# A change to a kernel

A Trainium2 kernel in raw Bass. Each change is traced through the code before it is run; then its result is given, and at the end why.

## The inputs

From the reference program:

~~~python
D_MODEL = 1024
BATCH = 1
SEQ = 1024
DEPTH = 2
DEC_BATCH = 8
DEC_SEQ = 16
PAST_LEN = 128
CHUNK = 64
N_HEADS = 16
HEAD_DIM = D_MODEL // N_HEADS
N_A_LAYERS = DEPTH // 2
N_B_LAYERS = DEPTH - N_A_LAYERS
BAND_CHUNKS = 8
BAND_PAST = BAND_CHUNKS * CHUNK
REL_CLIP = 128
N_REL = 2 * REL_CLIP + 1
D_FF = ((8 * D_MODEL // 3 + 255) // 256) * 256
Q_BLOCK = 128
EPS = 1e-6
NEG_INF = -1e30
kernel_name = "fox_yoco_chunkband_stream_step"
_drawn_inputs = setup_inputs
def setup_inputs(seed: int = 0) -> dict:
    key = jax.random.key(seed)
    ks = jax.random.split(key, 24)
    f32 = jnp.float32
    d_in = D_MODEL ** -0.5
    b_len = min(BAND_PAST, PAST_LEN)
    nrm = lambda k, shape, s: jax.random.normal(k, shape, f32) * s
    return {
        "x_prompt": nrm(ks[0], (BATCH, SEQ, D_MODEL), 1.0),
        "x_sample": nrm(ks[1], (DEC_BATCH, DEC_SEQ, D_MODEL), 1.0),
        "cache_a_k": nrm(ks[2], (N_A_LAYERS, DEC_BATCH, PAST_LEN, N_HEADS, HEAD_DIM), 1.0),
        "cache_a_v": nrm(ks[3], (N_A_LAYERS, DEC_BATCH, PAST_LEN, N_HEADS, HEAD_DIM), 1.0),
        "cache_a_logf": jax.nn.log_sigmoid(3.0 + nrm(ks[4], (N_A_LAYERS, DEC_BATCH, PAST_LEN, N_HEADS), 1.0)),
        "cache_b_k": nrm(ks[5], (DEC_BATCH, b_len, N_HEADS, HEAD_DIM), 1.0),
        "cache_b_v": nrm(ks[6], (DEC_BATCH, b_len, N_HEADS, HEAD_DIM), 1.0),
        "g_attn": 1.0 + nrm(ks[7], (DEPTH, D_MODEL), 0.02),
        "w_a_in": nrm(ks[8], (N_A_LAYERS, D_MODEL, 3 * D_MODEL + N_HEADS), d_in),
        "b_a_f": 3.0 + nrm(ks[9], (N_A_LAYERS, N_HEADS), 0.5),
        "w_a_out": nrm(ks[10], (N_A_LAYERS, D_MODEL, D_MODEL), d_in),
        "w_b_q": nrm(ks[11], (N_B_LAYERS, D_MODEL, D_MODEL), d_in),
        "rel_bias": nrm(ks[12], (N_B_LAYERS, N_HEADS, N_REL), 0.5),
        "w_b_out": nrm(ks[13], (N_B_LAYERS, D_MODEL, D_MODEL), d_in),
        "g_kv": 1.0 + nrm(ks[14], (D_MODEL,), 0.02),
        "w_kv": nrm(ks[15], (D_MODEL, 2 * D_MODEL), d_in),
        "g_ffn": 1.0 + nrm(ks[16], (DEPTH, D_MODEL), 0.02),
        "w_gate_up": nrm(ks[17], (DEPTH, D_MODEL, 2 * D_FF), d_in),
        "w_down": nrm(ks[18], (DEPTH, D_FF, D_MODEL), D_FF ** -0.5),
        "g_final": 1.0 + nrm(ks[19], (D_MODEL,), 0.02),
    }
def setup_inputs(seed=0):
    import zlib
    import numpy as np
    out = dict(_drawn_inputs(seed))
    spreads = {}
    factors = {'g_attn': 2.803, 'g_kv': 2.877, 'g_ffn': 2.837, 'g_final': 2.835}
    for name, (base, spread) in spreads.items():
        noise = np.random.default_rng([zlib.crc32(name.encode()), seed]).standard_normal(out[name].shape)
        drawn = base * np.exp(spread * noise) if base else spread * noise
        out[name] = __import__('jax').numpy.asarray(drawn.astype(out[name].dtype))
    for name, factor in factors.items():
        out[name] = (out[name] * factor).astype(out[name].dtype)
    return out
~~~

## The kernel

This version passes the check below. Parts that the changes do not touch are left out, as marked.

~~~python
from contextlib import ExitStack
import math
import concourse.bass as bass
from concourse import mybir
F32 = mybir.dt.float32
F32R = mybir.dt.float32r
ALU = mybir.AluOpType
ACT = mybir.ActivationFunctionType
P = 128
D = 1024
KC = D // P
HEADS = 16
# ... lines 13 to 15 left out
NT = QT + 1
TOK = NT * P
STREAMS = 8
NEW = 16
CACHED = 128
KT = QT + STREAMS + 1
DFF = 2816
PIECES = 4
WC = 512
# ... lines 25 to 31 left out
TOEP = (BAND_TILES + 1) * P + P
H_AT = 16512
SPACE_AT = H_AT + 38656
SPACE = 43264
# ... lines 36 to 41 left out
class Phase:
    def __init__(self, nc, name):
        self.nc, self.name, self.ctx, self.sems = nc, name, ExitStack(), []
    def sem(self, what):
        self.sems.append(self.nc.alloc_semaphore(f"{self.name}_{what}"))
        return self.sems[-1]
    def sb(self, what, shape, dt=F32):
        return self.ctx.enter_context(self.nc.sbuf_tensor(f"{self.name}_{what}", shape, dt))
# ... lines 50 to 53 left out
    def __exit__(self, *e):
        if self.sems and not any(e):
            self.nc.clear_and_free_semaphores(self.sems)
            self.nc.all_engine_barrier()
        return self.ctx.__exit__(*e)
def setup_block(nc, ident, half, load_gains):
    with Phase(nc, "setup") as ph:
        made = ph.sem("made")
        with nc.Block() as block:
            @block.sync
            def _(sp):
                load_gains(sp)
            @block.gpsimd
            def _(pool):
                pool.memset(half[:], -0.5).then_inc(made, 1)
                pool.memset(ident[:], 0.0).then_inc(made, 1)
# ... lines 70 to 72 left out
def stream_mask(pool, one, out, made):
# ... lines 74 to 76 left out
    for view, width, fill in ((one[:], NEW, 1.0), (out[:, 0:STREAMS * CACHED], CACHED, 0.0),
                              (out[:, STREAMS * CACHED:], NEW, 0.0)):
        view = view.rearrange("p (b k) -> p b k", b=STREAMS)
        pool.affine_select(out=view, in_=view, compare_op=ALU.not_equal, fill=fill, base=0,
                           pattern=[[-1, STREAMS], [0, width]], channel_multiplier=1).then_inc(made, 1)
class Norm:
    def __init__(self, ph, h, ident, half, xh, xl, ptr, x_in=None):
        self.ph, self.h, self.ident, self.half = ph, h, ident, half
        self.xh, self.xl, self.ptr, self.x_in = xh, xl, ptr, x_in
        self.sq = ph.sb("sq", [P, D], mybir.dt.bfloat16)
        self.ss = ph.sb("ss", [P, NT])
        self.ms = ph.sb("ms", [P, NT])
        self.rs = ph.sb("rs", [P, NT])
        self.xn = ph.sb("xn", [P, 2, D])
        self.squared, self.mean_ready, self.rs_ready = ph.sem("squared"), ph.sem("mean_ready"), ph.sem("rs_ready")
        self.xn_ready, self.turned = ph.sem("xn_ready"), ph.sem("turned")
        self.high_ready, self.low_ready = ph.sem("high_ready"), ph.sem("low_ready")
    def squares(self, act, t):
        if self.x_in:
            act.wait_ge(self.x_in[t], 16)
        if t:
            act.wait_ge(self.squared, t)
        act.activation(self.sq[:], self.h[:, t, :], ACT.Square,
                       accum_out=self.ss[:, t:t + 1]).then_inc(self.squared, 1)
    def rsqrt(self, pool, t):
        pool.wait_ge(self.squared, t + 1)
        pool.tensor_scalar(self.ms[:, t:t + 1], self.ss[:, t:t + 1], 1.0 / D, EPS,
                           ALU.mult, ALU.add).then_inc(self.mean_ready, 1)
        pool.wait_ge(self.mean_ready, t + 1)
        pool.tensor_tensor(out=self.rs[:, t:t + 1], in0=self.ms[:, t:t + 1], in1=self.half[:],
                           op=ALU.pow).then_inc(self.rs_ready, 1)
    def scaled(self, dve, t):
        dve.wait_ge(self.rs_ready, t + 1)
        if t >= 2:
            dve.wait_ge(self.turned, 2 * (t - 1))
        dve.tensor_scalar(self.xn[:, t % 2, :], self.h[:, t, :], self.rs[:, t:t + 1], None,
                          ALU.mult).then_inc(self.xn_ready, 1)
    def turn(self, pe, t):
        pe.wait_ge(self.xn_ready, t + 1)
        if t:
            pe.wait_ge(self.low_ready, 2 * t)
        for half in range(2):
            for j in range(4):
                c = 4 * half + j
                last = pe.transpose(self.ptr[:, half, j * P:(j + 1) * P],
                                    self.xn[:, t % 2, c * P:(c + 1) * P], self.ident[:])
            last.then_inc(self.turned, 1)
    def views(self, half, t):
        cols = slice(t * P, (t + 1) * P)
        src = self.ptr[:, half, :].rearrange("p (c n) -> p c n", c=4)
        return self.xh[:, 4 * half:4 * half + 4, cols], self.xl[:, 4 * half:4 * half + 4, cols], src
    def high(self, act, t):
        for half in range(2):
            xh, _, src = self.views(half, t)
            act.wait_ge(self.turned, 2 * t + half + 1)
            act.activation(xh, src, ACT.Copy).then_inc(self.high_ready, 1)
    def low(self, dve, t):
        for half in range(2):
            xh, xl, src = self.views(half, t)
            dve.wait_ge(self.high_ready, 2 * t + half + 1)
            dve.tensor_tensor(xl, src, f32(xh), ALU.subtract).then_inc(self.low_ready, 1)
    def ready(self, pe, t):
        pe.wait_ge(self.low_ready, 2 * t + 2)
def split_high(act, high, raw, gain, c):
    if gain is None:
        return act.activation(high, raw, ACT.Copy)
    return act.activation(high, raw, ACT.Copy, scale=gain[:, c:c + 1])
def split_low(dve, low, raw, high, gain, c):
    if gain is None:
        return dve.tensor_tensor(low, raw, f32(high), ALU.subtract)
    return dve.scalar_tensor_tensor(low, raw, gain[:, c:c + 1], f32(high), ALU.mult, ALU.subtract)
def product(pe, out, xh, xl, wh, wl, first, last, joined=False):
# ... lines 149 to 160 stand in the diff
    SPAN = TOK // SPANS
# ... lines 162 to 168 stand in the diff
        return full + (t + 1 if (kinds[n] == "q") == queries else 0)
    def dmas_of(kind):
# ... lines 171 to 185 left out
    def chunks_of(eng, body):
        before = {k: [0] * len(v) for k, v in dmas_of("").items()}
        for n, kind in enumerate(kinds):
            per = dmas_of(kind)
            body(Chunk(n, kind, before))
            before = {k: [b + per[k][x] for x, b in enumerate(v)] for k, v in before.items()}
    with Phase(nc, name) as ph:
# ... lines 193 to 199 stand in the diff
            tl = pw.sb("tl", [P, NTS, WC])
            craw = pw.sb("craw", [P, NCS, WC])
            ch = pw.sb("ch", [P, NCS, WC])
# ... lines 203 to 212 stand in the diff
            stored = [pw.sem(f"stored{i}") for i in range(NS)]
            kt = pw.ps("kt", [P, WC])
            t_done, th_done, tl_done = pw.sem("t_done"), pw.sem("th_done"), pw.sem("tl_done")
            t_stored = [pw.sem(f"t_stored{i}") for i in range(NTS)]
            ct = pw.ps("ct", [P, WC])
            c_loaded = [pw.sem(f"c_loaded{i}") for i in range(NCS)]
            c_done, ch_done, cl_done = pw.sem("c_done"), pw.sem("ch_done"), pw.sem("cl_done")
            c_stored = [pw.sem(f"c_stored{i}") for i in range(NCS)]
            def chunk_high(act, n, between=None):
                if n:
                    act.wait_ge(raw_loaded, 16 * PIECES * n)
                elif gains_loaded:
                    act.wait_ge(*gains_loaded)
                for c in range(KC):
                    if n:
# ... lines 228 to 234 stand in the diff
                    if between and c == 1:
                        between()
            def chunk_low(dve, n, between=None):
                for c in range(KC):
                    dve.wait_ge(wh_ready, KC * n + c + 1)
                    split_low(dve, wl[:, c, :], wraw[:, c, :], wh[:, c, :], gain_of(n), c).then_inc(wl_ready, 1)
# ... lines 241 to 253 left out
            def multiply(pe, n, t):
                acc_free(pe, n, t)
                for c in range(KC):
# ... lines 257 to 262 left out
                    else:
                        rows = slice(t * P, (t + 1) * P)
                        last = product(pe, acc[:, t % 3, :], xh[:, c, rows], xl[:, c, rows],
                                       wh[:, c, :], wl[:, c, :], c == 0, c == KC - 1)
                    if t == tiles_of(kinds[n]) - 1 and c < KC - 1:
# ... lines 268 to 274 stand in the diff
            def query_low(dve, ck, t):
                dve.wait_ge(th_done, ck.before["halves"][0] + t + 1)
                dve.scalar_tensor_tensor(tl[:, t % NTS, 0:SPAN].bitcast(F32R), acc[:, t % 3, 0:SPAN], SCALE,
# ... lines 278 to 284 stand in the diff
                    here = sum(len(stage_stores(ck.kind, 0, u, None)) for u in range(t % NS, t, NS))
                wait(eng, stored[t % NS], 16 * (before + here))
                before = ck.before["turns"][0]
                wait(eng, t_done, before + (t - NS + 1 if ck.kind != "v" else 0))
                eng.activation(stage[:, t % NS, :], acc[:, t % 3, :], ACT.Copy,
# ... lines 290 to 302 left out
            def wait_turned_slot(eng, ck, t):
# ... lines 304 to 310 left out
                wait(eng, t_stored[t % NTS], 16 * (before + here))
# ... lines 312 to 338 left out
            def after_tile(eng, ck, t, turned_part, cached_part):
# ... lines 340 to 342 left out
                elif ck.kind == "k":
                    turned_part(eng, ck, t - 1)
                    cached_part(eng, ck, t - 1)
            with nc.Block() as block:
                @block.sync
# ... lines 348 to 356 stand in the diff
                        gates.load(nc, sp)
                    seen = {}
# ... lines 359 to 371 left out
                    def heads_stored():
                        for i in range(NTS):
                            sp.wait_ge(t_stored[i], 16 * totals["turned"][i])
                        for i in range(NCS):
                            sp.wait_ge(c_stored[i], 16 * totals["cached"][i])
# ... lines 377 to 381 left out
                    for n, kind in enumerate(kinds):
# ... lines 383 to 387 left out
                        for t in range(tiles_of(kind)):
                            if n + 1 < chunks and 1 <= t <= PIECES:
                                if t == 1:
                                    sp.wait_ge(wl_ready, KC * (n + 1))
                                part = slice((t - 1) * KC // PIECES, t * KC // PIECES)
# ... lines 393 to 404 left out
                            if kind == "k" and t:
# ... lines 406 to 410 left out
                                if u + NCS < STREAMS:
                                    sp.dma_start(craw[:, u % NCS, :], cached(i, u + NCS)).then_inc(c_loaded[u % NCS], 16)
# ... lines 413 to 420 left out
                            sp.wait_ge(stored[i], 16 * totals["stage"][i])
                @block.gpsimd
# ... lines 423 to 434 stand in the diff
                        for t in range(tiles_of(ck.kind)):
                            if first:
# ... lines 437 to 452 left out
                                    empty(act, ck, t)
                                after_tile(act, ck, t - 1 if first and t < NT - 1 else t, turned_high, cached_high)
# ... lines 455 to 462 stand in the diff
                        for t in range(tiles_of(ck.kind)):
                            if first:
# ... lines 465 to 483 left out
                def _(pe):
# ... lines 485 to 504 left out
class Gate:
    def __init__(self, ph, norm, ptr, ident, gain, sources, lf_p, lf_s, negcum, cq):
        self.xh, self.xl, self.ptr, self.ident, self.gain, self.sources = norm.xh, norm.xl, ptr, ident, gain, sources
        self.lf_p, self.lf_s, self.negcum, self.cq = lf_p, lf_s, negcum, cq
        self.wraw = ph.sb("g_wraw", [P, KC, HEADS])
        self.w2 = ph.sb("g_w2", [P, KC, 2 * HEADS], F32R)
        self.bf = ph.sb("g_bf", [2 * HEADS, 1])
        self.clf = ph.sb("g_clf", [P, STREAMS, HEADS])
        self.tri, self.trib = ph.sb("g_tri", [P, P]), ph.sb("g_trib", [P, P])
        self.zt, self.u, self.w, self.e = (ph.sb(f"g_{n}", [P, NT * HEADS]) for n in ("zt", "u", "w", "e"))
        self.lf = ph.sb("g_lf", [P, NT, HEADS])
        self.nlast = ph.sb("g_nlast", [HEADS, P])
        self.pg = ph.ps("g_pg", [P, WC])
        spare = norm.xn[:].rearrange("p a d -> p (a d)")
        self.z, self.ncum = spare[0:2 * HEADS, 0:TOK], spare[0:HEADS, 0:(KT - 1) * P]
        self.loaded, self.split, self.made = ph.sem("g_loaded"), ph.sem("g_split"), ph.sem("g_made")
        self.projected, self.biased = ph.sem("g_projected"), ph.sem("g_biased")
        self.turned, self.past_summed, self.summed = ph.sem("g_turned"), ph.sem("g_past_summed"), ph.sem("g_summed")
        self.exped, self.logged = ph.sem("g_exped"), ph.sem("g_logged")
        self.chain, self.past_done = ph.sem("g_chain"), ph.sem("g_past_done")
        self.cq_turned, self.cq_ready = ph.sem("g_cq_turned"), ph.sem("g_cq_ready")
        self.lf_stored, self.cum_stored = ph.sem("g_lf_stored"), ph.sem("g_cum_stored")
        self.steps = 0
    def load(self, nc, sp):
        wf, bf, clf = self.sources
        with nc.allow_non_contiguous_dma("small"):
            sp.dma_start(self.wraw[:], wf.rearrange("(c p) n -> p c n", p=P)).then_inc(self.loaded, 16)
            sp.dma_start(self.clf[:], clf.rearrange("b k h -> k b h")).then_inc(self.loaded, 16)
            sp.wait_ge(self.made, 1)
            sp.dma_start(self.bf[0:HEADS], bf.rearrange("(h o) -> h o", o=1)).then_inc(self.loaded, 16)
# ... lines 535 to 545 left out
    def act(self, act, n, t):
        if (n, t) == (0, 5):
            act.wait_ge(self.split, 1)
            act.activation(self.w2[:, :, 0:HEADS], self.wraw[:], ACT.Copy).then_inc(self.split, 1)
# ... lines 550 to 661 left out
class FirstHead:
    AT = SPACE_AT + 122880
    def __init__(self, nc, name, sem, ks_d, qh_d, ql_d, stores, negcum=None, toep=None):
        at = [self.AT]
        def take(what, shape, dt=F32):
            place = at[0]
            at[0] += 4 * math.prod(shape[1:])
            return nc.alloc_sbuf_tensor_at(f"{name}_{what}", shape, dt, offset=place)
        self.sources, self.negcum, self.toep, self.stores = (ks_d, qh_d, ql_d), negcum, toep, 16 * stores
        self.ks, self.q2 = take("ks0", [P, KT * P], F32R), take("q20", [P, 2, TOK], F32R)
        if negcum is not None:
            self.ncb, self.ncs = take("ncb0", [P, QT * P]), take("ncs0", [P, 2 * P])
        else:
            self.toe, self.toes = take("toe0", [P, TOEP - P]), take("toes0", [P, CACHED + NEW])
        self.end = at[0]
        self.kq_in, self.b_in, self.last_stored = sem(f"{name}_kq_in"), sem(f"{name}_b_in"), sem(f"{name}_last_stored")
    def load(self, sp):
        ks_d, qh_d, ql_d = self.sources
        sp.dma_start(f32(self.ks[:]), ks_d[0]).then_inc(self.kq_in, 16)
        sp.dma_start(f32(self.q2[:, 0, :]), qh_d[0]).then_inc(self.kq_in, 16)
        sp.dma_start(f32(self.q2[:, 1, :]), ql_d[0]).then_inc(self.kq_in, 16)
        if self.negcum is not None:
            load_sums(sp, self.negcum, 0, self.ncb, self.ncs, self.b_in)
# ... lines 685 to 690 stand in the diff
    def __init__(self, nc, name, sem, att_d):
        self.raw = [nc.alloc_sbuf_tensor_at(f"{name}_att{i}", [P, 2, KC, P], F32, offset=self.AT + 8 * KC * P * i)
                    for i in range(self.TILES)]
        self.att_d = att_d
        self.first_stored, self.late_stored = sem(f"{name}_first_stored"), sem(f"{name}_late_stored")
        self.att_in = [sem(f"{name}_att_in{i}") for i in range(self.TILES)]
    def load(self, sp):
        for n in range(self.TILES):
            for u in range(2):
                sp.dma_start(self.raw[n][:, u], self.att_d[u, :, n * P:(n + 1) * P].rearrange("(c p) n -> p c n", p=P)
                             ).then_inc(self.att_in[n], 16)
    def all_stored(self, eng):
        eng.wait_ge(self.late_stored, 32)
def load_sums(sp, negcum, hd, ncb, ncs, loaded):
    sp.dma_start(ncb[:], negcum[hd:hd + 1, 0:QT * P].to_broadcast([P, QT * P])).then_inc(loaded, 16)
    for x in range(STREAMS):
        at = QT * P + x * P
        sp.dma_start(ncs[x * NEW:(x + 1) * NEW, 0:P], negcum[hd:hd + 1, at:at + P].to_broadcast([NEW, P])
                     ).then_inc(loaded, 16)
    sp.dma_start(ncs[:, P:], negcum[hd:hd + 1, (KT - 1) * P:].to_broadcast([P, P])).then_inc(loaded, 16)
def attention_block(nc, name, ident, ks_d, qh_d, ql_d, v_parts, out_d, sums, next_w, first, then, cq=None, negcum=None,
                    toep=None):
    fox = negcum is not None
    S = QT
    UH = NT
    N = HEADS * UH
# ... lines 717 to 734 left out
    GROUPS_OF = []
# ... lines 736 to 765 left out
        for at, n, src in v_parts:
# ... lines 767 to 772 left out
    with Phase(nc, name) as ph:
        ph.sb("space", [P, SPACE - KC * WC])
        mneg = ph.sb("mneg", [P, PB])
        at = [SPACE_AT + 4 * KC * WC]
        def take(what, shape, dt=F32):
# ... lines 778 to 800 left out
        at[0] = first.end
# ... lines 802 to 812 left out
        score_ps = ph.ps("score", [P, 3 * WC])
# ... lines 814 to 845 left out
        with nc.Block() as block:
# ... lines 847 to 1030 left out
                def begun(hd):
                    r = begun_round[hd]
                    act.wait_ge(t_done, r + 1)
                    act.activation(half_st[:].rearrange("p (b x) -> p b x", b=STREAMS),
                                   tp[:, r % TB, 0:2 * P].rearrange("p (b u x) -> p b u x", b=STREAMS, u=2)[:, :, 0, :],
                                   ACT.Copy).then_inc(th_done, 1)
# ... lines 1037 to 1063 left out
                def begun(hd):
                    r = begun_round[hd]
                    dve.wait_ge(th_done, r + 1)
                    dve.tensor_tensor(whole_st[:].rearrange("p (b x) -> p b x", b=STREAMS),
                                      tp[:, r % TB, 0:2 * P].rearrange("p (b u x) -> p b u x", b=STREAMS, u=2)[:, :, 1, :],
                                      half_st[:].rearrange("p (b x) -> p b x", b=STREAMS), ALU.add).then_inc(tl_done, 1)
# ... lines 1070 to 1112 left out
            def _(pe):
# ... lines 1114 to 1123 left out
                def score(n):
# ... lines 1125 to 1188 left out
                for s in STEPS:
                    if turned_at(s) is not None:
# ... lines 1191 to 1200 stand in the diff
    def __init__(self, rel_ap, line, toep, sem):
        self.rel_ap, self.line, self.toep = rel_ap, line, toep
        self.loaded, self.made = sem("rel_loaded"), sem("row_made")
        self.line_stored, self.bias_stored = sem("line_stored"), sem("bias_stored")
    def lie(self, rb, row):
        self.rb, self.row = rb, row
    def load(self, sp):
        sp.dma_start(self.rb[:], self.rel_ap).then_inc(self.loaded, 16)
    def store(self, sp):
        sp.wait_ge(self.made, 2)
        sp.dma_start(self.line, self.row[:]).then_inc(self.line_stored, 16)
    def slide(self, sp):
        sp.wait_ge(self.line_stored, 16)
        sp.dma_start(self.toep[0], slid(self.line, P - 1, P, TOEP - P)).then_inc(self.bias_stored, 16)
        for b in range(STREAMS):
            sp.dma_start(self.toep[1][:, b * NEW:(b + 1) * NEW, :],
                         slid(self.line, 4 * P - 1, NEW, CACHED + NEW)).then_inc(self.bias_stored, 16)
    def all_stored(self, sp):
        sp.wait_ge(self.bias_stored, 16 * (1 + STREAMS))
    def act(self, act):
        far = TOEP - NREL
        act.wait_ge(self.loaded, 16)
# ... lines 1223 to 1225 left out
class Final:
    def __init__(self, ph, norm, h, g_ap, y_of, g, order):
        self.h, self.g_ap, self.y_of, self.norm = h, g_ap, y_of, norm
        self.g, self.order = g, order
        self.g_loaded, self.y_ready = ph.sem("g_final_loaded"), ph.sem("y_ready")
        self.stored = [ph.sem(f"y_stored{i}") for i in range(2)]
    def load(self, sp):
        sp.dma_start(self.g[:], self.g_ap.partition_broadcast(P)).then_inc(self.g_loaded, 16)
    def squares(self, act, n):
        t = self.order[n]
        act.wait_ge(self.norm.squared, NT + n)
        act.activation(self.norm.sq[:], self.h[:, t, :], ACT.Square,
                       accum_out=self.norm.ss[:, t:t + 1]).then_inc(self.norm.squared, 1)
    def rsqrt(self, pool, n):
        x, t = self.norm, self.order[n]
        pool.wait_ge(x.squared, NT + n + 1)
        pool.tensor_scalar(x.ms[:, t:t + 1], x.ss[:, t:t + 1], 1.0 / D, EPS,
                           ALU.mult, ALU.add).then_inc(x.mean_ready, 1)
        pool.wait_ge(x.mean_ready, NT + n + 1)
        pool.tensor_tensor(out=x.rs[:, t:t + 1], in0=x.ms[:, t:t + 1], in1=x.half[:],
                           op=ALU.pow).then_inc(x.rs_ready, 1)
    def scaled(self, dve, n):
        t = self.order[n]
        if n == 0:
            dve.wait_ge(self.g_loaded, 16)
        dve.wait_ge(self.norm.rs_ready, NT + n + 1)
        if n >= 2:
            dve.wait_ge(self.stored[n % 2], 16 * (n // 2))
        dve.scalar_tensor_tensor(self.norm.xn[:, n % 2, :], self.h[:, t, :], self.norm.rs[:, t:t + 1], self.g[:],
                                 ALU.mult, ALU.mult).then_inc(self.y_ready, 1)
    def store(self, sp, n):
        sp.wait_ge(self.y_ready, n + 1)
        sp.dma_start(self.y_of(self.order[n]), self.norm.xn[:, n % 2, :]).then_inc(self.stored[n % 2], 16)
# ... lines 1259 to 1261 left out
class Stats:
    def __init__(self, ph, half):
        self.half = half
# ... lines 1265 to 1271 stand in the diff
    K2 = KC // 2
    NB = 7
# ... lines 1274 to 1278 left out
    RAW = 3
    FC = FT // 2
# ... lines 1281 to 1290 left out
    FIRST_SUM = 2
    EARLY, ROOM = 4, 6
    TILES = (0, 1, 2, 3, 4, 5, 8, 6, 7)
# ... lines 1294 to 1307 left out
    def step(p, c):
        return FC * DOWN.index(p) + c
# ... lines 1310 to 1322 left out
    with Phase(nc, name) as ph:
# ... lines 1324 to 1326 left out
        at = [SPACE_AT]
        def take(what, shape, dt=F32, place=None):
# ... lines 1329 to 1331 left out
            if place is None:
                place = at[0]
# ... lines 1334 to 1341 left out
        at[0] = SPACE_AT
# ... lines 1343 to 1354 left out
        xn = take("xn", [P, 2, D])
        s3_first = take("s30", [P, K2, P])
        at[0] = raw_at
        raw = [take(f"raw{i}", [P, KC, 2, P]) for i in range(2)]
# ... lines 1359 to 1388 left out
        st.sq, st.xn = take("junk_last", [P, D], mybir.dt.bfloat16, place=block_at[0] + 12 * D), y_tiles
# ... lines 1390 to 1413 left out
        prod = ph.sem("prod")
# ... lines 1415 to 1424 left out
        s3_made, s2_made, s1_made, s4_made = (ph.sem(x) for x in ("s3_made", "s2_made", "s1_made", "s4_made"))
        dxh_ready, dxl_ready = ph.sem("dxh_ready"), ph.sem("dxl_ready")
# ... lines 1427 to 1429 left out
        d11_done, d21_done, d22_done, d12_done, ds_done = (
            ph.sem(x) for x in ("d11_done", "d21_done", "d22_done", "d12_done", "ds_done"))
# ... lines 1432 to 1488 left out
        with nc.Block() as block:
            @block.sync
            def _(sp):
# ... lines 1492 to 1494 left out
                def load_hidden(g):
                    f0, f1 = XG[g]
                    place, at_f = (hx[0], 0) if f1 <= 12 else (hx[1], 12)
# ... lines 1498 to 1530 left out
                for n in range(NT):
# ... lines 1532 to 1537 left out
                    sp.dma_start(h_d[:, TILES[n], :], h[:, TILES[n], :]).then_inc(kept[TILES[n]], 16)
# ... lines 1539 to 1542 left out
                for f in range(FT):
# ... lines 1544 to 1548 left out
                    if 0 <= f - FIRST_SUM < FC:
                        store_sums(f - FIRST_SUM)
                    sp.wait_ge(hid1_done, 2 * f + 2)
# ... lines 1552 to 1558 stand in the diff
                        sp.wait_ge(t_stored, 64 * FC)
                        for x in range(4):
# ... lines 1561 to 1564 left out
                        for g in range(NB):
                            sp.wait_ge(prod, products(FT - 1, g, 0))
# ... lines 1567 to 1574 left out
                sp.wait_ge(prod, 2 * NB * FT)
# ... lines 1576 to 1583 left out
                for x in range(WS, STEPS):
                    load_down(x)
                    if x in later:
                        load, which = later[x]
                        load(which)
                    if distances and x == 4 * FC:
                        distances.all_stored(sp)
                    if end and x == step(3, 0):
# ... lines 1592 to 1597 stand in the diff
                    end.all_stored(sp)
                if stored_before:
                    sp.wait_ge(*stored_before)
            @block.gpsimd
            def _(pool):
                def rsqrt(t):
                    n = turn_of[t]
                    pool.wait_ge(st.squared, n + 1)
                    pool.tensor_scalar(st.ms[:, t:t + 1], st.ss[:, t:t + 1], 1.0 / D, EPS, ALU.mult, ALU.add
                                       ).then_inc(st.mean_ready, 1)
                    pool.wait_ge(st.mean_ready, n + 1)
                    pool.tensor_tensor(out=st.rs[:, t:t + 1], in0=st.ms[:, t:t + 1], in1=half[:], op=ALU.pow
                                       ).then_inc(st.rs_ready, 1)
                def differences():
                    pool.wait_ge(evac_done, evacs[LAST_OF[0]])
                    pool.wait_ge(diff_done, diffs[LAST_OF[0]])
                    pool.tensor_tensor(out=x_in(0, 1), in0=x_in(0, 6), in1=x_in(0, 4), op=ALU.subtract).then_inc(t_done, 1)
                    pool.wait_ge(t_done, 1)
                    pool.tensor_tensor(out=x_in(0, 5), in0=x_in(0, 2), in1=x_in(0, 1), op=ALU.subtract).then_inc(t_done, 1)
# ... lines 1617 to 1632 left out
                def third_sum(f):
                    b = raw[f % 2][:, K2:KC]
                    place = ring_in(NB * f + 6)
# ... lines 1636 to 1683 left out
                            if x == 10:
                                third_sum(f + 1)
# ... lines 1686 to 1691 stand in the diff
                    if (half_, c) in ((0, 0), (1, 0), (1, KC // 2)):
                        act.wait_ge(wo_in[half_ + c // (KC // 2)], 16)
                    act.activation(wo_high[half_][:, c, :], wo_raw[half_][:, c, :], ACT.Copy).then_inc(woh_ready, 1)
                def att_high(n):
                    for half_ in range(2):
                        part = slice(4 * half_, 4 * half_ + 4)
# ... lines 1698 to 1700 left out
                def squares(t):
                    n = turn_of[t]
                    act.wait_ge(res_done, n + 1)
                    if n:
                        act.wait_ge(st.squared, n)
                    act.activation(junk[:], h[:, t, :], ACT.Square, accum_out=st.ss[:, t:t + 1]).then_inc(st.squared, 1)
                def evacuate(t):
# ... lines 1708 to 1715 left out
                    for u, y, off, first, n in piece_of(t):
                        for half_, i in ((1, 6),) if u else ((0, 0), (1, 2)):
                            src = bank[:, 6 + half_, :].rearrange("p (c n) -> p c n", c=K2)[:, :, first:first + n]
                            act.activation(x_in(y, i)[:, :, off:off + n], src, ACT.Copy).then_inc(evac_done, 1)
# ... lines 1720 to 1836 left out
                for x in range(2, STEPS):
# ... lines 1838 to 1843 left out
                    if end and x - step(3, 4) in (0, 2, 4, 6):
                        n = (x - step(3, 4)) // 2
                        if n == 0:
                            act.wait_ge(s4_made, 4)
# ... lines 1848 to 1853 stand in the diff
                            act.wait_ge(d12_done, n - 3)
                        else:
                            act.wait_ge(ds_done, 3)
                        end.squares(act, n)
            @block.vector
            def _(dve):
# ... lines 1860 to 1863 left out
                def att_add(n):
                    if n < start.TILES:
                        dve.wait_ge(start.att_in[n], 32)
                    else:
                        dve.wait_ge(att_in[n % RAW], 32 * (n // RAW + (n % RAW >= start.TILES)))
                    for half_ in range(2):
                        part, other = (att_raw[n % RAW][:, u, 4 * half_:4 * half_ + 4, :] for u in range(2))
                        dve.tensor_tensor(part, part, other, ALU.add).then_inc(added, 1)
                def att_scale(n):
                    for half_ in range(2):
                        part = att_raw[n % RAW][:, 0, 4 * half_:4 * half_ + 4, :]
# ... lines 1875 to 1878 left out
                def att_low(n):
                    for half_ in range(2):
                        part = slice(4 * half_, 4 * half_ + 4)
# ... lines 1882 to 1888 left out
                def scaled(t):
                    n = turn_of[t]
                    if n == 0:
                        dve.wait_ge(gain_in, 16)
                    dve.wait_ge(st.rs_ready, n + 1)
                    if n >= ROOM:
                        dve.wait_ge(kept[t], 16)
                    elif n >= 2:
                        dve.wait_ge(turned, 2 * (n - 1))
                    dve.scalar_tensor_tensor(normed(n), h[:, t, :], st.rs[:, t:t + 1], g_row[:], ALU.mult, ALU.mult
                                             ).then_inc(xn_ready, 1)
# ... lines 1900 to 2102 left out
                for x in range(2, STEPS):
# ... lines 2104 to 2135 left out
                    if end and x - step(3, 6) in (0, 2, 4):
                        end.scaled(dve, (x - step(3, 6)) // 2)
                for j in range(4):
# ... lines 2139 to 2144 stand in the diff
                        end.scaled(dve, n)
            @block.tensor
            def _(pe):
                def spread_sums(n):
                    pe.wait_ge(rows_ready, n + 1)
                    for half_ in range(2):
                        if n:
                            pe.wait_ge(att_scaled, 2 * (n - 1) + half_ + 1)
                        for j in range(4):
                            c = 4 * half_ + j
                            pair = rows[:, n % 2, 2 * c:2 * c + 2, :].rearrange("p u d -> p (u d)")
# ... lines 2156 to 2205 left out
                def down(s, tiles):
# ... lines 2207 to 2211 left out
                    for j in tiles:
                        if c == 0:
                            bank_free(p, j)
                        part = slice(j * P, (j + 1) * P)
# ... lines 2216 to 2256 left out
def build(nc, a, o):
# ... lines 2258 to 2269 left out
    cbk, cbv = (flat(a[n], "b t h d -> b t (h d)") for n in ("cache_b_k", "cache_b_v"))
    def scratch(name, shape):
        return nc.dram_tensor(name, shape, F32, kind="Internal").ap()
# ... lines 2273 to 2279 left out
    line = scratch("distances", (HEADS, TOEP))
    toep = scratch("band_bias", (HEADS, P, TOEP - P)), scratch("stream_bias", (HEADS, P, CACHED + NEW))
    def weights(w, at=0):
        v = w.rearrange("(c p) n -> p c n", p=P)
        return lambda n: v[:, :, bass.ds(n * WC + at, WC)]
    def query_stores(i, j, cols, high, low):
        out = []
        for dst, part in ((qh_d, high), (ql_d, low)):
# ... lines 2288 to 2294 left out
    def place(i, to):
        out = []
        for dst, row, t, src in to:
# ... lines 2298 to 2303 left out
    def cached_stores(i, b, high, low):
# ... lines 2305 to 2326 left out
    with Phase(nc, "all") as al:
        h = al.sb("h", [P, NT, D])
        ident = al.sb("ident", [P, P])
        half = al.sb("half", [P, 1])
        cq = al.sb("cq", [P, NT, HEADS])
        sums = al.sb("sums", [P, NT, HEADS])
        x_in = [al.sem(f"x_in{t}") for t in range(NT)]
# ... lines 2334 to 2343 left out
        gains_in = al.sem("gains_in")
# ... lines 2345 to 2351 left out
        fox_first = FirstHead(nc, "fox", al.sem, ks_d, qh_d, ql_d, len(fox_stage("v", 1, NT - 1, None)), negcum=negcum)
        dense_block(nc, "qkv", h, ident, half, lambda n: w_qkv((4, 0, 1, 2, 3, 5)[n]), "vqqkkv",
                    gain_of=lambda n: gain["attn0"], gains_loaded=(gains_in, 16 * len(names)),
                    stage_stores=fox_stage, query_stores=query_stores, turned_stores=key_stores,
                    cached=lambda i, b: cak[b, :, i * WC:(i + 1) * WC], cached_stores=cached_stores,
                    x_in=x_in, load_x=load_x,
                    gate=lambda ph, norm, ptr: Gate(ph, norm, ptr, ident, gain["attn0"],
                                                   (w_in[:, 3 * D:], a["b_a_f"][0], a["cache_a_logf"][0]),
                                                   lfp, lfs, negcum, cq), ahead=fox_first)
        w_out = a["w_a_out"][0]
        fox_then = OutStart(nc, "fox_then", al.sem, at_d)
        with Phase(nc, "first_out") as first:
            wraw = first.sb("w", [P, KC, WC]), nc.alloc_sbuf_tensor_at("first_w1", [P, KC, WC], F32, offset=SPACE_AT + 4 * KC * WC)
# ... lines 2365 to 2379 stand in the diff
            wraw = second.sb("w", [P, KC, WC]), nc.alloc_sbuf_tensor_at("second_w1", [P, KC, WC], F32, offset=SPACE_AT + 4 * KC * WC)
            w_here = [al.sem(f"second_w{i}") for i in range(3)]
            attention_block(nc, "band", ident, ks_d, qh_d, ql_d, parts(vb_d[0:QT * P], cbv, vb_d[QT * P:]), at_d, sums,
                            [(wraw[(i + 1) // 2], weights(w_out)((i + 1) // 2), w_here[i]) for i in range(3)], band_first, band_then, toep=toep)
        out_ffn_block(nc, "ffn1", h, h_d, hid_d, wt_d, ident, half, at_d, sums, (wraw, w_here), band_then,
                      a["g_ffn"][1], a["w_gate_up"][1], a["w_down"][1],
                      final=(a["g_final"], lambda t: y_p[t * P:(t + 1) * P, :] if t < QT else y_s),
                      stored_before=(kept, 32))
# ... lines 2388 to 2407 left out
~~~

## The check

Each version is built for the chip and then run in the instruction-level simulator with its race detector on. The run must end, and the outputs must be finite and agree with the reference within bounds. A version can fail by a data race, a semaphore race, a deadlock, NaN or inf, wrong values, a read of memory that it has not written, or a refusal by the build. The simulator fills memory that was never written with NaN and refuses most reads of bytes that still belong to an earlier tile. The race detector takes semaphore waits and drains, with what follows from them, as order. Queue order serves between TensorE's matmuls and transposes, except in the row-tile case below; on another engine it does not order a compute instruction's write after an earlier compute instruction's read, whatever the distance. It also counts as data races, when nothing orders them, two engines on one PSUM bank and 32-partition quadrant, reads included; two matmuls from different row tiles of one tiling mode into one bank and quadrant; and two Pool instructions in which different Q7 cores both read or both write the same 16 partitions, the cores being counted from each operand's start partition. A wait on an engine's compute instruction covers its earlier compute instructions. Most reads of SBUF or PSUM bytes last written under another tensor's name are refused, padding included.

## Change 1, to the kernel above

~~~diff
--- before.py
+++ after.py
@@ -149,12 +149,16 @@
     pe.matmul(out, xh, wh, start=first, stop=False, skip_group_check=joined)
     pe.matmul(out, xh, wl, start=False, stop=False, skip_group_check=joined)
     return pe.matmul(out, xl, wh, start=False, stop=last, skip_group_check=joined)
+def load_pieces(sp, raw, w, loaded):
+    for i, sem in enumerate(loaded):
+        part = slice(i * KC // PIECES, (i + 1) * KC // PIECES)
+        sp.dma_start(raw[:, part, :], w[:, part, :]).then_inc(sem, 16)
 class Chunk:
     def __init__(self, n, kind, before):
         self.n, self.kind, self.before = n, kind, before
 def dense_block(nc, name, h, ident, half, w_of, kinds, gain_of=lambda n: None,
                 stage_stores=None, query_stores=None, turned_stores=None, cached=None, cached_stores=None, x_in=None, load_x=None,
-                gains_loaded=None, gate=None, ahead=None):
+                gains_loaded=None, gate=None, ahead=None, begun=None):
     chunks = len(kinds)
     NS, NTS, NCS = 3, 3, 2
     SPANS = 3
@@ -162,7 +166,7 @@
     NQ = SPANS * WC // P
     def tiles_of(kind):
         return NQ if kind == "q" else NT
-    def begun(n):
+    def tiles_before(n):
         return sum(tiles_of(x) for x in kinds[:n])
     def emptied(queries, n, t):
         full = sum(tiles_of(x) for x in kinds[:n] if (x == "q") == queries)
@@ -193,7 +197,11 @@
         xh = ph.sb("xh", [P, KC, TOK], F32R)
         xl = ph.sb("xl", [P, KC, TOK], F32R)
         with Phase(nc, name + "w") as pw:
-            wraw = pw.sb("raw", [P, KC, WC])
+            if begun:
+                pw.sb("begun", [P, (begun.RAW_AT - begun.AT) // 4 + KC * WC])
+                wraw = begun.raw
+            else:
+                wraw = pw.sb("raw", [P, KC, WC])
             wh = pw.sb("h", [P, KC, WC], F32R)
             wl = pw.sb("l", [P, KC, WC], F32R)
             th = pw.sb("th", [P, NTS, WC])
@@ -203,10 +211,15 @@
             cl = pw.sb("cl", [P, NCS, WC])
             acc = pw.ps("acc", [P, 3, WC])
             ptr = pw.ps("ptr", [P, 2, WC])
-            src = Norm(pw, h, ident, half, xh, xl, ptr, x_in)
+            if begun:
+                src = begun.norm
+                pw.sems += begun.sems
+                src.xh, src.xl, src.ptr = xh, xl, ptr
+            else:
+                src = Norm(pw, h, ident, half, xh, xl, ptr, x_in)
             raw_loaded = pw.sem("raw_loaded")
             gates = gate(pw, src, ptr) if gate else None
-            piece_loaded = [pw.sem(f"piece_loaded{i}") for i in range(PIECES)]
+            piece_loaded = begun.loaded if begun else [pw.sem(f"piece_loaded{i}") for i in range(PIECES)]
             wh_ready, wl_ready, w_used = pw.sem("wh_ready"), pw.sem("wl_ready"), pw.sem("w_used")
             acc_ready, acc_used, q_used = pw.sem("acc_ready"), pw.sem("acc_used"), pw.sem("q_used")
             stage = pw.sb("stage", [P, NS, WC])
@@ -228,7 +241,7 @@
                         if c < KC - 1:
                             act.wait_ge(w_used, (KC - 1) * (n - 1) + c + 1)
                         else:
-                            act.wait_ge(acc_ready, begun(n))
+                            act.wait_ge(acc_ready, tiles_before(n))
                     elif c % (KC // PIECES) == 0:
                         act.wait_ge(piece_loaded[c // (KC // PIECES)], 16)
                     split_high(act, wh[:, c, :], wraw[:, c, :], gain_of(n), c).then_inc(wh_ready, 1)
@@ -268,7 +281,7 @@
                         last.then_inc(w_used, 1)
                 last.then_inc(acc_ready, 1)
             def query_high(act, ck, t):
-                act.wait_ge(acc_ready, begun(ck.n) + t + 1)
+                act.wait_ge(acc_ready, tiles_before(ck.n) + t + 1)
                 wait_turned_slot(act, ck, t)
                 act.activation(th[:, t % NTS, 0:SPAN].bitcast(F32R), acc[:, t % 3, 0:SPAN], ACT.Copy, scale=SCALE
                                ).then_inc(th_done, 1)
@@ -278,7 +291,7 @@
                                          th[:, t % NTS, 0:SPAN], ALU.mult, ALU.subtract).then_inc(q_used, 1)
             def empty(eng, ck, t):
                 n = ck.n
-                eng.wait_ge(acc_ready, begun(n) + t + 1)
+                eng.wait_ge(acc_ready, tiles_before(n) + t + 1)
                 before = ck.before["stage"][t % NS]
                 here = 0
                 if ck.kind in ("v", "k"):
@@ -348,9 +361,8 @@
                 def _(sp):
                     if load_x:
                         load_x(sp, 0, 2)
-                    for i in range(PIECES):
-                        part = slice(i * KC // PIECES, (i + 1) * KC // PIECES)
-                        sp.dma_start(wraw[:, part, :], w_of(0)[:, part, :]).then_inc(piece_loaded[i], 16)
+                    if not begun:
+                        load_pieces(sp, wraw, w_of(0), piece_loaded)
                     if load_x:
                         load_x(sp, 2, NT)
                     if gates:
@@ -423,12 +435,13 @@
                 def _(pool):
                     if gates:
                         gates.pool(pool)
-                    for t in range(NT):
+                    for t in range(begun.TILES if begun else 0, NT):
                         src.rsqrt(pool, t)
                 @block.scalar
                 def _(act):
-                    src.squares(act, 0)
-                    src.squares(act, 1)
+                    if not begun:
+                        src.squares(act, 0)
+                        src.squares(act, 1)
                     chunk_high(act, 0, lambda: src.high(act, 0))
                     def chunk(ck):
                         first = ck.n == 0
@@ -455,8 +468,9 @@
                     chunks_of(act, chunk)
                 @block.vector
                 def _(dve):
-                    src.scaled(dve, 0)
-                    src.scaled(dve, 1)
+                    if not begun:
+                        src.scaled(dve, 0)
+                        src.scaled(dve, 1)
                     chunk_low(dve, 0, lambda: src.low(dve, 0))
                     def chunk(ck):
                         first = ck.n == 0
@@ -685,6 +699,25 @@
         else:
             sp.dma_start(self.toe[:], self.toep[0][0]).then_inc(self.b_in, 16)
             sp.dma_start(self.toes[:], self.toep[1][0]).then_inc(self.b_in, 16)
+class ProjectionStart:
+    AT = SPACE_AT + 2 * 4 * KC * TOK
+    RAW_AT = AT + 2 * D + 3 * P + 8 * D
+    TILES = 2
+    def __init__(self, nc, name, h, ident, half, w):
+        self.nc, self.name, self.sems, self.at, self.w = nc, name, [], self.AT, w
+        self.norm = Norm(self, h, ident, half, None, None, None)
+        assert self.at <= self.RAW_AT
+        self.raw = nc.alloc_sbuf_tensor_at(f"{name}_raw", [P, KC, WC], F32, offset=self.RAW_AT)
+        self.loaded = [self.sem(f"loaded{i}") for i in range(PIECES)]
+    def sem(self, what):
+        self.sems.append(self.nc.alloc_semaphore(f"{self.name}_{what}"))
+        return self.sems[-1]
+    def sb(self, what, shape, dt=F32):
+        size = (4 if dt == F32 else 2) * math.prod(shape[1:])
+        place, self.at = self.at, self.at + (size + P - 1) // P * P
+        return self.nc.alloc_sbuf_tensor_at(f"{self.name}_{what}", shape, dt, offset=place)
+    def load(self, sp):
+        load_pieces(sp, self.raw, self.w, self.loaded)
 class OutStart:
     AT = SPACE_AT + 129024
     TILES = 2
@@ -1191,10 +1224,10 @@
                         turn(turned_at(s))
                     if begun_at(s) is not None:
                         begin(begun_at(s))
+                    if 0 <= s < N:
+                        score(s)
                     if group_at(s, LV) is not None:
                         values(group_at(s, LV))
-                    if 0 <= s < N:
-                        score(s)
 def slid(rows_ap, start, rows, cols):
     return bass.AP(tensor=rows_ap.tensor, offset=start, ap=[[rows_ap.shape[1], rows_ap.shape[0]], [-1, rows], [1, cols]])
 class Distances:
@@ -1265,7 +1298,7 @@
         self.ss, self.ms, self.rs = ph.sb("ss", [P, NT]), ph.sb("ms", [P, NT]), ph.sb("rs", [P, NT])
         self.squared, self.mean_ready, self.rs_ready = ph.sem("squared"), ph.sem("mean_ready"), ph.sem("rs_ready")
 def out_ffn_block(nc, name, h, h_d, hid_d, wt_d, ident, half, att_d, sums, first_w, start, g_ap, wgu, wdn, final=None,
-                  keep=None, distances=None, stored_before=None):
+                  keep=None, distances=None, stored_before=None, following=None):
     FT = DFF // P
     HALF = TOK // 2
     WIDE = (2 * P, HALF - 2 * P)
@@ -1552,7 +1585,7 @@
                     sp.dma_start(hid_d[f, :, 1, :], u3[f % 2][:]).then_inc(hid1_stored[f % 2], 16)
                     if 0 <= f + 1 - FIRST_SUM < FC:
                         load_parts(f + 1 - FIRST_SUM)
-                    if distances and f == 1:
+                    if distances and f == FIRST_SUM + FC + 1:
                         distances.slide(sp)
                     if f == FT - 2:
                         sp.wait_ge(wl_ready, NB * FT)
@@ -1592,6 +1625,10 @@
                         sp.wait_ge(s4_made, 4)
                         sp.wait_ge(dxl_ready, step(5, 4))
                         end.load(sp)
+                    if following and x == step(3, 0):
+                        sp.wait_ge(s4_made, 7)
+                        sp.wait_ge(dxl_ready, step(5, 7))
+                        following.load(sp)
                 if end:
                     for t in range(NT):
                         end.store(sp, t)
@@ -1686,6 +1723,9 @@
                 if end:
                     for n in range(NT):
                         end.rsqrt(pool, n)
+                if following:
+                    for n in range(following.TILES):
+                        following.norm.rsqrt(pool, n)
             @block.scalar
             def _(act):
                 def out_high(half_, c):
@@ -1848,6 +1888,12 @@
                             act.wait_ge(dxl_ready, step(5, 4))
                         act.wait_ge(d22_done, n + 1)
                         end.squares(act, n)
+                if following:
+                    act.wait_ge(s4_made, 4)
+                    act.wait_ge(dxl_ready, step(5, 4))
+                    for n in range(following.TILES):
+                        act.wait_ge(d12_done, n + 1)
+                        following.norm.squares(act, n)
                 if end:
                     for n in range(4, NT):
                         if n < NT - 1:
@@ -2139,6 +2185,8 @@
                     block_out(3, j)
                     if end:
                         end.scaled(dve, 3 + j)
+                    if following and 1 <= j <= following.TILES:
+                        following.norm.scaled(dve, j - 1)
                 streams_out(2)
                 if end:
                     for n in range(7, NT):
@@ -2365,15 +2413,17 @@
             w_here = [al.sem(f"first_w{i}") for i in range(3)]
             attention_block(nc, "fox", ident, ks_d, qh_d, ql_d, parts(avp, cav, avs), at_d, sums,
                             [(wraw[(i + 1) // 2], weights(w_out)((i + 1) // 2), w_here[i]) for i in range(3)], fox_first, fox_then, cq=cq, negcum=negcum)
+        w_kv, w_q = weights(a["w_kv"]), weights(a["w_b_q"][0])
+        band_start = ProjectionStart(nc, "band_start", h, ident, half, w_kv(2))
         out_ffn_block(nc, "ffn0", h, h_d, hid_d, wt_d, ident, half, at_d, sums, (wraw, w_here), fox_then,
                       a["g_ffn"][0], a["w_gate_up"][0], a["w_down"][0], keep=keep_rows,
-                      distances=Distances(a["rel_bias"][0], line, toep, al.sem))
-        w_kv, w_q = weights(a["w_kv"]), weights(a["w_b_q"][0])
+                      distances=Distances(a["rel_bias"][0], line, toep, al.sem), following=band_start)
         band_first = FirstHead(nc, "band", al.sem, ks_d, qh_d, ql_d, len(band_stage("v", 1, NT - 1, None)), toep=toep)
         dense_block(nc, "band_in", h, ident, half, lambda n: w_q(n - 3) if n in (3, 4) else w_kv((2, 0, 1, 0, 0, 3)[n]),
                     "vkkqqv", gain_of=lambda n: gain["attn1" if n in (3, 4) else "kv"],
                     stage_stores=band_stage, query_stores=query_stores, turned_stores=key_stores,
-                    cached=lambda i, b: cbk[b, :, i * WC:(i + 1) * WC], cached_stores=cached_stores, ahead=band_first)
+                    cached=lambda i, b: cbk[b, :, i * WC:(i + 1) * WC], cached_stores=cached_stores, ahead=band_first,
+                    begun=band_start)
         w_out = a["w_b_out"][0]
         band_then = OutStart(nc, "band_then", al.sem, at_d)
         with Phase(nc, "second_out") as second:
~~~

### Trace

1. Hunks in order.
 - `load_pieces` is the four-piece weight load moved into a helper.
 - `dense_block` gains `begun`, and the old function `begun` becomes `tiles_before`.
 - `wraw` and the Norm may come from `begun`, with a placeholder tensor "begun" allocated in `pw`; `piece_loaded` and the Norm semaphores come from it too.
 - The sync, gpsimd, scalar and vector queues of the dense block skip the first load, `rsqrt`, `squares` and `scaled` of tiles 0 and 1.
 - `ProjectionStart` is new: fixed SBUF addresses and 11 semaphores.
 - Attention issues `score(s)` before `values`.
 - `out_ffn_block` gets `following`, adding a load on sync, `rsqrt` on Pool, `squares` on ACT and `scaled` on DVE. `distances.slide` moves from f == 1 to f == FIRST_SUM + FC + 1.
 - `build` creates `band_start` and passes it to "ffn0" and "band_in".

2. Rename. All printed callers (`chunk_high`, `query_high`, `empty`) now use `tiles_before`. The attention block's `begun(hd)` is a separate local name. A left-out dense line could still call the old function; the printed lines show none.

3. Addresses of `ProjectionStart`. SPACE_AT = 16512 + 38656 = 55168. TOK = 1152, so AT = 55168 + 2·4·8·1152 = 128896. `sq` takes 2048 bytes, `ss`, `ms` and `rs` take 36 each rounded to 128 (384 in all), and `xn` takes 8192. The end is 139520 = RAW_AT, so the assert holds. `raw` is 16384 bytes, ending at 155904. The placeholder has 2656 + 4096 words = 27008 bytes, 128896 to 155904. With `xh` at SPACE_AT (36864 bytes) and `xl` behind it, the placeholder starts at 128896 and matches.

4. Semaphore counts of the carried Norm. `squared` reaches 2 in ffn0, and in "band_in" `rsqrt` starts at t = 2 waiting for 3. `mean_ready` and `rs_ready` continue at 3. `xn_ready` is 2 on entry, and `turn(0)` waits 1. `turned`, `high_ready` and `low_ready` start at 0. `pw.sems += begun.sems` clears all 11 after the dense block. `piece_loaded[i]` reaches 16 once and is waited at 16. The counts agree.

5. Could the early norm deadlock or read an unfinished `h`? ACT waits `d12_done` 1 for tile 0, then 2 for tile 1. DVE runs `block_out(3, 0)`, `block_out(3, 1)`, then `scaled(0)`, which waits `rs_ready` 1: Pool, `squared` 1, `d12_done` 1. `scaled(1)` follows `block_out(3, 2)` and needs `d12_done` 2. If `block_out(3, j)` raises `d12_done`, which is left out, the chain has no cycle, and the semaphores order DVE's later read of `h` after its write. New operands are SBUF on Pool, ACT and DVE, so they are legal.

6. Do the early tensors overwrite live hidden tiles of ffn0? The tile addresses there are left out. Guards are `s4_made` 4 with `dxl_ready` step(5,4) for the norm, and 7 with step(5,7) for `raw`. Nothing printed contradicts them, and nothing printed proves them.

7. Attention swap: both calls remain once per step, and the waits inside `score` and `values` are mostly left out. `slide` still precedes `distances.all_stored`, which comes in the later down loop, and it still waits `line_stored` 16. No fault shows in either.

8. What does the placeholder do to the tensors after it in `pw`? Old order and bytes:
 - `raw` 128896 to 145280
 - `h` to 161664
 - `l` to 178048
 - `th` to 184192, `tl` to 190336
 - `craw` to 194432, `ch` to 198528, `cl` to 202624
 - then Norm and `stage`.
New order with `begun`:
 - placeholder to 155904
 - `h` (`wh`) to 172288
 - `l` (`wl`) 172288 to 188672
 - `th` to 194816, `tl` to 200960
 - `craw` to 205056, `ch` to 209152, `cl` to 213248
 - `stage` to 219392.
That fits under 229376, so space is not refused. But every tensor after the placeholder has moved up 10624 bytes.

9. Who else has a fixed address here? "band_in" has `ahead=band_first`, and `FirstHead.AT = SPACE_AT + 122880` = 178048. That was exactly the end of `wl`. Its `ks0` is KT·P·4 = 17·128·4 = 8704 bytes, 178048 to 186752. `q20` is 2·1152·4 = 9216 bytes, to 195968. Formerly both lay on `th`, `tl`, `craw` and `ch`, which only key and query chunks use, and `heads_stored` waits for those chunks' stores. Now `ks0` lies inside `wl`: 178048 − 172288 = 5760, in slice c = 2 (4096 to 6144), on through c = 7 up to offset 14464. `q20` covers the rest of c = 7 up to 16384. The diff leaves `FirstHead.AT` alone.

10. Is `wl` still live when `FirstHead.load` runs? The kinds are "vkkqqv". Chunk 5, a v chunk, is last, and its `multiply` reads `wl[:, c, :]` for c = 0..7 in every tile t = 0..8, through `product`'s second matmul. The line issuing `ahead.load` is left out. The printed design is that the load needs only the turned and cached stores (`t_stored`, `c_stored`), and `last_stored` with `len(band_stage("v", 1, NT - 1, None))` tracks the last v stores separately, so that the first head loads beside the v chunk. Under such waits chunk 5's matmuls are not ordered with the DMA: `heads_stored` covers work through chunk 4 only. A load held back until the last matmul would be safe, but that would defeat its name and placement over `th`.

11. Nature of the failure. The sync DMA writes `ks0` into SBUF while TensorE reads `wl` slices 2 to 7 of chunk 5. Tile 0's reads before the write, and later tiles' reads after it, have no semaphore joining them to it. The Trainium skill's DMA page states that the ordering a kernel author has for DMAs is the completion semaphore; nothing on PE waits `kq_in` in the dense block, and the DMA waits for no chunk 5 `acc_ready`. A read under the wrong tensor's name would be the second symptom, wrong values a third.

12. "qkv" keeps the old layout with `begun=None`, so `fox_first` remains correct. The forecast is therefore a data race in "band_in" on `wl` against `band_ks0`. It stands above the unseen ffn0 overlay, with some doubt because the load's exact place is left out.

Verdict before the run: it fails with a data race (chance of passing: 14 in 100).

### Result

The version failed with a data race.

~~~text
RaceCondition: Single-core race (core 0)
WRITE(band_ks0_20260) without proper synchronization with prior op READ(band_inw_l) which is PE instruction #10571, but this WRITE is only synchronized with PE instructions through #10563. The current op is SDMA packets on HWDGE queue of SP (qSPDynamicHW) engines 0,1,2,3,4,5,6,7,8,9,10,11,12,13,14,15 (#1261 on engine 0).
Prior Instruction I-23188 :  PE Matmult out=[dt.float32@band_inw_acc_set+1024:[[1536, 128], [1, 512]]] in=[dt.float32r@band_inw_l_set+1024:[[4096, 128], [1, 512]], dt.float32r@band_in_xh_set+2944:[[9216, 128], [1, 128]]] start_tensor_calc=False stop_tensor_calc=False tile_size=(128, 128) tile_position=(0, 0) 
Current Instruction I-20665 :  SP DMACopy wait:S[band_inw_c_stored1]>=512 out=[dt.float32@band_ks0_20260_set:[[2176, 128], [1, 2176]]] in=[dt.float32@k_split_set:[[2176, 128], [1, 2176]]] queue=qSPDynamicHW mode=Copy oob_is_err=True cce_op=AluOpType.bypass single_packet=False ant_dge_precooked=True  update:S[all_band_kq_in]+=16
~~~

## Trying a fix

Step 9 found it: the message's `band_inw_l_set+1024` is slice c = 2 of `wl`, which `band_ks0` enters at word 1440, while the DMA waits only `c_stored1>=512`. `th` to `cl` must lie at `FirstHead.AT` again, and `wl` above them.

~~~diff
--- before.py
+++ after.py
@@ -204,5 +204,8 @@
                 wraw = pw.sb("raw", [P, KC, WC])
             wh = pw.sb("h", [P, KC, WC], F32R)
-            wl = pw.sb("l", [P, KC, WC], F32R)
+            if begun:
+                pw.sb("gap", [P, (FirstHead.AT - begun.RAW_AT) // 4 - 2 * KC * WC])
+            else:
+                wl = pw.sb("l", [P, KC, WC], F32R)
             th = pw.sb("th", [P, NTS, WC])
             tl = pw.sb("tl", [P, NTS, WC])
@@ -210,4 +213,6 @@
             ch = pw.sb("ch", [P, NCS, WC])
             cl = pw.sb("cl", [P, NCS, WC])
+            if begun:
+                wl = pw.sb("l", [P, KC, WC], F32R)
             acc = pw.ps("acc", [P, 3, WC])
             ptr = pw.ps("ptr", [P, 2, WC])
~~~

The gap is 1440 words, so `th` to `cl` take 178048 to 202624 again, the bytes whose stores the early load waits for. `wl` then ends at 219008 and `stage` at 225152, under 229376, and "qkv" keeps its layout. `toe0` and `toes0` should likely end below 202624, though `BAND_TILES` is not printed. The larger risk is a fault that the first one hid, in the swapped band attention or in "ffn1", neither of which the failed run may have reached. Chance of passing: 85 in 100.

The patched version passed the check.

The patched version passed, though it was not run on a chip. The patch cures the fault: it adds no wait, and keeps the early load, the early norm and the attention swap. It gives up 5760 bytes to "gap". "the DMA waits only `c_stored1>=512`" is false: `heads_stored` also waits `t_stored`, and the message has the DMA ordered behind PE through #10563. "must lie at `FirstHead.AT`" is too strong: moving `FirstHead.AT` was not tried. The end of `toes0` was a stated guess.

## Why change 1 failed

The deciding rule comes from the message and agrees with the Trainium skill's overview: engines run in parallel, and unsynchronised access to the same memory is a real hazard. Before the change `wl` ended exactly at 178048, so `ks0` and `q20` of the same early load touched only `th`, `tl`, `craw` and `ch`. A chip could be harmed, as weights may be overwritten before tiles 5 to 8 read them (not run).

The trace in hindsight. The forecast was right. Step 9 decided it, by setting the shifted `wl` against the fixed `FirstHead.AT`.

Step 8, "every tensor after the placeholder has moved up 10624 bytes", is false for `stage`. The Norm tensors that stood before it, at least 2048 + 108 + 8192 = 10348 bytes, left `pw`, so it moved at most 276 bytes.

Step 11, "the DMA waits for no chunk 5 `acc_ready`", likely misleads. The read is the eighth matmul of tile 5 (`xh` offset 2944 = 2·1152 + 640), and the message has PE ordered through the matmul before that tile. Tiles 0 to 4 are thus covered and the later ones are not. For the same reason its claim that tile 0's reads have no semaphore joining them to the write is false, and so is step 10's "chunk 5's matmuls are not ordered with the DMA" for tiles 0 to 4, if the chunk is the last one.

Step 10 rested on the left-out issue of `ahead.load`; the message settles that it is not ordered behind the whole chunk. Its "the load needs only the turned and cached stores" is not shown by the printed lines and is too narrow, since the message also has the load ordered behind PE through #10563. Steps 5 to 7 also leaned on left-out lines. The patched version keeps the early tensors' addresses in ffn0, the guards and the attention swap, and its pass bears them out.

To carry over. When a placeholder or tensor in a stacked SBUF scope grows, recompute the end of every tensor behind it against each fixed `alloc_sbuf_tensor_at` address loaded while that scope is live, here `FirstHead.AT` against the end of `wl`. An overlap is safe where the load is ordered after the last use of those bytes, as it was for `th` to `ch`.
